# A change to a kernel

A Trainium2 kernel in raw Bass. Each change is traced through the code before it is run; then its result is given, and at the end why.

## The inputs

From the reference program:

~~~python
D_MODEL = 1024
BATCH = 1
SEQ = 512
DEPTH = 1
CTX_LEN = 256
GRID_W = 64
N_SUBLAYERS = 3
D_FF = 2816
FFN_HALF = 0.5
GLA_HEADS = 4
GLA_DK = 64
GLA_DV = 128
GLA_GATE_RANK = 16
GLA_GATE_NORMALIZER = 16.0
HGRN_HEADS = 4
HGRN_DK = 128
HGRN_DV = 128
GLA_QK = GLA_HEADS * GLA_DK
GLA_V = GLA_HEADS * GLA_DV
HGRN_K = HGRN_HEADS * HGRN_DK
HGRN_V = HGRN_HEADS * HGRN_DV
MIX_WIDTH = GLA_V + HGRN_V
IN_SPLITS = (GLA_QK, GLA_QK, GLA_V, GLA_V, GLA_GATE_RANK, GLA_GATE_RANK, HGRN_K, HGRN_K, HGRN_K, HGRN_V, HGRN_V)
IN_WIDTH = sum(IN_SPLITS)
CHUNK = 32
LN_EPS = 1e-5
NORM_EPS = 1e-6
POS_THETA = 10000.0
DN_ALPHA = (2.0 * DEPTH) ** 0.25
DN_BETA = (8.0 * DEPTH) ** -0.25
kernel_name = "hybrid_gla_hgrn2_dit_layer"
_drawn_inputs = setup_inputs
def setup_inputs(seed: int = 0) -> dict:
    key = jax.random.key(seed)
    ks = jax.random.split(key, 24)
    f32 = jnp.float32
    def w(k, shape, fan_in, scale=1.0):
        return jax.random.normal(k, shape, f32) * (scale * fan_in ** -0.5)
    def noise(k, shape, scale):
        return jax.random.normal(k, shape, f32) * scale
    n_mod = 3 * N_SUBLAYERS
    return {
        "x": jax.random.normal(ks[0], (BATCH, SEQ, D_MODEL), f32),
        "c": jax.random.normal(ks[1], (BATCH, D_MODEL), f32),
        "ctx": jax.random.normal(ks[2], (BATCH, CTX_LEN, D_MODEL), f32),
        "c_ctx": jax.random.normal(ks[3], (D_MODEL,), f32),
        "w_ada": w(ks[4], (DEPTH, D_MODEL, n_mod * D_MODEL), D_MODEL, 0.5),
        "b_ada": noise(ks[5], (DEPTH, n_mod * D_MODEL), 0.02),
        "ln_gain": 1.0 + noise(ks[6], (DEPTH, N_SUBLAYERS, D_MODEL), 0.05),
        "ln_bias": noise(ks[7], (DEPTH, N_SUBLAYERS, D_MODEL), 0.02),
        "ffn1_w_in": w(ks[8], (DEPTH, D_MODEL, 2 * D_FF), D_MODEL),
        "ffn1_w_out": w(ks[9], (DEPTH, D_FF, D_MODEL), D_FF, DN_BETA),
        "w_mix_in": w(ks[10], (DEPTH, D_MODEL, IN_WIDTH), D_MODEL),
        "gla_a2_fwd": w(ks[11], (DEPTH, GLA_GATE_RANK, GLA_QK), GLA_GATE_RANK),
        "gla_a2_bwd": w(ks[12], (DEPTH, GLA_GATE_RANK, GLA_QK), GLA_GATE_RANK),
        "gla_a_bias_fwd": noise(ks[13], (DEPTH, GLA_QK), 0.1),
        "gla_a_bias_bwd": noise(ks[14], (DEPTH, GLA_QK), 0.1),
        "hgrn_lb_logits": noise(ks[15], (2, DEPTH + 1, HGRN_K), 0.1),
        "gla_norm_gain": 1.0 + noise(ks[16], (DEPTH, GLA_DV), 0.05),
        "hgrn_norm_gain": 1.0 + noise(ks[17], (DEPTH, HGRN_DV), 0.05),
        "w_mix_out": w(ks[18], (DEPTH, MIX_WIDTH, D_MODEL), MIX_WIDTH, DN_BETA),
        "ffn2_w_in": w(ks[19], (DEPTH, D_MODEL, 2 * D_FF), D_MODEL),
        "ffn2_w_out": w(ks[20], (DEPTH, D_FF, D_MODEL), D_FF, DN_BETA),
    }
def setup_inputs(seed=0):
    import zlib
    import numpy as np
    out = dict(_drawn_inputs(seed))
    spreads = {}
    factors = {'ctx': 7.275,
     'c_ctx': 8.0,
     'b_ada': 5.222,
     'gla_a2_fwd': 3.587,
     'gla_a_bias_fwd': 8.0,
     'gla_a_bias_bwd': 8.0,
     'hgrn_lb_logits': 8.0,
     'gla_norm_gain': 8.0,
     'hgrn_norm_gain': 8.0}
    for name, (base, spread) in spreads.items():
        noise = np.random.default_rng([zlib.crc32(name.encode()), seed]).standard_normal(out[name].shape)
        drawn = base * np.exp(spread * noise) if base else spread * noise
        out[name] = jnp.asarray(drawn.astype(out[name].dtype))
    for name, factor in factors.items():
        out[name] = (out[name] * factor).astype(out[name].dtype)
    return out
~~~

## The kernel

This version passes the check below. Parts that the changes do not touch are left out, as marked.

~~~python
from contextlib import ExitStack
import concourse.bass as bass
from concourse import mybir
F32 = mybir.dt.float32
F32R = mybir.dt.float32r
I32 = mybir.dt.int32
ALU = mybir.AluOpType
ACT = mybir.ActivationFunctionType
P = 128
D = 1024
KT = D // P
FF = 2816
CTX, SEQ = 256, 512
TOK = CTX + SEQ
TT = TOK // 128
TC, TL = CTX // P, SEQ // P
CHUNK = 32
CPT = P // CHUNK
HALF = 64
NH = SEQ // HALF
W = 512
ALPHA = 2.0 ** 0.25
C_GQ, C_GK, C_GV, C_GG, C_LR = 0, 256, 512, 1024, 1536
C_RQ, C_RFF, C_RFB, C_RI, C_RG = 1568, 2080, 2592, 3104, 3616
R_BADA, R_GBIAS, R_LB, R_GAIN, R_C = 0, 72, 76, 92, 96
N_CONST, N_ROWS = 94, 112
SLOT = 8 * 256
ADA_FIRST, ADA_BLOCKS, ADA_SLOTS = 8, 36, 6
ADA_SEQ = [0, 4, 1, 5, 2, 6, 3, 7] + list(range(8, ADA_BLOCKS))
GROUPS = [("G", 0), ("G", 1), ("H", 0), ("H", 1), ("H", 2), ("H", 3)]
# ... lines 31 to 37 stand in the diff
    kind, n = GROUPS[g]
    return ((2 * n, 0, 64), (2 * n + 1, 64, 64)) if kind == "G" else ((n + 4, 0, 128),)
def weight_jobs():
    jobs = []
    def ffn(tag):
        for part, tiles in enumerate(FFN_PARTS[tag]):
            jobs.extend((tag, "in", part, j) for j in range(tiles))
            jobs.extend((tag, "out", part, half, s) for half in range(2) for s in range(len(OUT_STEPS[tiles])))
    ffn("L1")
    ffn("C")
    jobs.extend(("V", v, ab) for v in range(2) for ab in range(2))
    jobs.append(("LR",))
    for g, (kind, _) in enumerate(GROUPS):
        jobs.extend(("mix", g, name) for name in (("q", "gate0", "k", "gate1") if kind == "G" else
                                                  ("q", "f0", "gate0", "f1")))
    jobs.extend(("early", ks) for ks in range(2))
    jobs.extend((("mo", 1, 0), ("mo", 0, 1), ("mo", 1, 1)))
    ffn("L2")
    return jobs
JOBS = weight_jobs()
JOB = {key: i for i, key in enumerate(JOBS)}
def last_out_job(key):
    tag, part, half, _ = key
    return JOB["mo", half, 1] if tag == "M" else JOB[tag, "out", part, half, len(OUT_STEPS[FFN_PARTS[tag][part]]) - 1]
L2_FIRST = JOB["L2", "in", 0, 0]
def slot_of(i):
    if i < L2_FIRST:
        return 2 if JOBS[i] == ("mo", 1, 1) else i % 2
    return ((L2_FIRST + 1) % 2, L2_FIRST % 2, 2)[(i - L2_FIRST - 1) % 3] if i > L2_FIRST else 3
USES = [sum(slot_of(j) == slot_of(i) for j in range(i)) for i in range(len(JOBS))]
L1_JOBS = [i for i, key in enumerate(JOBS) if key[0] == "L1"]
# ... lines 69 to 92 left out
STAT = counted([("pre", "lat", 0, i) for i in range(TL)] + [("pre", "ctx", 0, i) for i in range(TC)]
               + [("post", "lat", 0, i) for i in range(TL)] + [("pre", "lat", 1, i) for i in range(TL)]
               + [(what, "ctx", 1 if what == "pre" else 0, i) for what in ("post", "pre") for i in range(TC)]
               + [(what, "lat", 2 if what == "pre" else 1, p + i) for p in (0, 2) for what in ("post", "pre")
# ... lines 97 to 104 left out
def std_counts():
    out, n = {}, 0
    batches = [[("pre", "lat", 0, i)] for i in range(TL)]
    batches += [[("pre", "ctx", 0, i) for i in range(TC)]]
    batches += [[("post", "lat", 0, i) for i in range(TL)], [("pre", "lat", 1, i) for i in range(TL)]]
# ... lines 110 to 116 left out
def build(nc, t, out):
    with ExitStack() as ctx:
# ... lines 119 to 125 left out
        xl = sb("xl", [P, TL, D])
# ... lines 127 to 138 left out
        mv = sb("mv", [P, TL + TC, 2])
        std = sb("std", [P, TL + TC])
        rstd = sb("rstd", [P, TL + TC])
# ... lines 142 to 198 left out
        first_xn = xn[:, :], hfull0[:, :, :].rearrange("p a b -> p (a b)")
        with ExitStack() as s2:
            v_raw, v_hi, v_lo, beside = [], [], [], []
            for kind, (dst, dt) in (("raw", (v_raw, F32)), ("hi", (v_hi, F32R)), ("lo", (v_lo, F32R))):
                for s in range(2):
                    dst.append(sb(f"half_{kind}{s}", [P, SLOT // 2], dt, s2))
                    beside.append(sb(f"beside_{kind}{s}", [P, SLOT // 2], F32, s2))
            X0, L, K, EX = (b[:, 0:TOK] for b in beside[0:4])
            CS = [b[:, TOK:TOK + CTX] for b in beside[0:2]]
            B, C = (beside[4][:, i * SEQ:(i + 1) * SEQ] for i in range(2))
            Q = [beside[5][:, i * SEQ:(i + 1) * SEQ] for i in range(2)]
            def per_direction(d):
                return (sb(f"tail{d}", [P, TOK], F32, s2), sb(f"tail_u{d}", [P, 3 * P], F32, s2),
                        sb(f"kinv{d}", [P, SEQ], F32, s2), sb(f"qdec{d}", [P, SEQ], F32, s2),
                        sb(f"qstate{d}", [P, SEQ], F32, s2))
            set0 = per_direction(0)
            attT = [sb(f"attT{d}", [P, TL, P], F32, s2) for d in range(2)]
            ktok = sb("ktok", [P, 5, P], F32, s2)
            St = sb("state", [P, TL, P], F32, s2)
            sb("unused", [P, 256], F32, s2)
            mT = sb("mT", [P, KT, SEQ], F32, s2)
            vtok = sb("vtok", [P, TT, D], F32, s2)
            set1 = per_direction(1)
            gates = [sb(f"gate{i}", [P, SEQ], F32, s2) for i in range(4)]
            lr = sb("lr", [96, TOK], F32R, s2)
            SQ = sb("squares", [P, SEQ], F32, s2)
        TAIL, TAILU, KINV, QDEC, QST = zip(set0, set1)
        TAILX = [TAIL[d][:, CTX:TOK] for d in range(2)]
        second_att = mT[:, 6, :].rearrange("p (a b) -> p a b", b=P)
        gate_dram = nc.dram_tensor("gate_rows", (4, KT, P), F32, kind="Internal").ap()
        ps = ctx.enter_context(nc.psum_tensor("ps", [P, 8, W], F32))
# ... lines 230 to 236 stand in the diff
        def stat_col(what, i):
            return i if what == "lat" else TL + i
        def is_last(q):
            return q >= PRE["lat", 2, 0]
        def gate_spread(queue, n, tiles_before):
            queue.wait_ge(s_gate_row, 16 * (n + 1))
            queue.wait_ge(s_yev, tiles_before)
            row = gate_dram[n:n + 1].rearrange("o k c -> o (k c)")
            queue.dma_start(gate_b[:, :], row.broadcast_to([P, D])).then_inc(s_gate, 16)
        def h_full(q):
            i = q - PRE["lat", 2, 0]
            return (between_h[i - 1] if i > 0 else hfull0)[:, :, :]
        def x_norm(q):
            return (between_xn if is_last(q) and (q - PRE["lat", 2, 0]) % 2 else xn)[:, :]
        def hidden_bank(tag, part, j):
            return {("L2", 0, 2): 6, ("L1", 0, 2): 4}.get((tag, part, j), 2 * (j % 2))
        def turn_banks(q):
            if is_last(q):
                return (0, 1) if q == PRE["lat", 2, 1] else (4, 5)
            if PRE["lat", 1, 0] <= q < PRE["ctx", 1, 0]:
                return (4, 5) if (q - PRE["lat", 1, 0]) % 2 == 0 else (6, 7)
            return (5, 6) if q < PRE["lat", 1, 0] else (6, 7)
        def ada_slot(m):
            return ada_slots[m % ADA_SLOTS if m < ADA_FIRST else 0]
        def tokens_of(tag):
            return (SEQ, CTX) if tag == "C" else (0, SEQ)
        def hidden_of(tag):
            return {"L1": hid_lat, "C": hid_ctx, "L2": hid_last}[tag]
        def h_cols(q):
            what, _, i = list(PRE)[q]
            c0 = (0 if what == "lat" else SEQ) + i * P
# ... lines 268 to 340 left out
        s_fxn = sem("first_tokens_normalized")
        s_fturned = sem("first_tokens_turned")
        s_xnT = sem("first_turned_tokens_taken")
        s_fada = sem("first_ada_products_done")
        s_frow = sem("first_ada_rows_taken")
        s_fpair = sem("first_ada_pair_turned")
        s_fout = sem("first_ada_pair_evacuated")
# ... lines 348 to 468 left out
        def _(sp):
# ... lines 470 to 506 left out
            def tokens(i):
                sp.dma_start(xl[:, i, :], t["x"][i * P:(i + 1) * P, :]).then_inc(s_x[i], 16)
# ... lines 509 to 556 left out
            for i in range(TL):
                sp.wait_ge(s_xnew, POST["lat", 2, i] + 1)
                sp.dma_start(out[i * P:(i + 1) * P, :], xl[:, i, :]).then_inc(s_out, 16)
            sp.wait_ge(s_out, 16 * TL)
        @block.gpsimd
        def _(pool):
# ... lines 563 to 572 left out
            def positions(i):
                pool.wait_ge(s_x[i], 16)
                pool.wait_ge(s_pcol, 16)
                nc.gpsimd.tensor_tensor(xl[:, i, W:D], xl[:, i, W:D], pcol[:, :], ALU.add).then_inc(s_pos, 1)
# ... lines 577 to 609 left out
            def state_queries(g, d):
# ... lines 611 to 614 left out
                nc.gpsimd.tensor_tensor(QST[d][:, :].rearrange("p (n c) -> p n c", c=HALF),
                                        QDEC[d][:, :].rearrange("p (n c) -> p n c", c=HALF),
                                        fq[d][:, :].unsqueeze(2).to_broadcast([P, NH, HALF]), ALU.mult
# ... lines 618 to 637 left out
        def _(act):
# ... lines 639 to 656 left out
            def std_of(what, stream, s, a, b):
                act.wait_ge(s_stat, STAT[what, stream, s, b - 1] + 1)
                c = stat_col(stream, 0)
                nc.scalar.activation(std[:, c + a:c + b], mv[:, c + a:c + b, 1], ACT.Sqrt, bias=eps_ln[:, :]
                                     ).then_inc(s_std, 1)
            def centred_std(what, stream, s, i):
                c, n = stat_col(stream, i), STAT[what, stream, s, i]
                act.wait_ge(s_stat, n + 1)
                nc.scalar.activation(between_sq[:, :], x_of(stream, i), ACT.Square, bias=mv[:, c, 0:1], scale=-1.0,
                                     accum_out=mv[:, c, 1:2]).then_inc(s_sum, 1)
                act.wait_ge(s_sum, n - STAT["post", "ctx", 0, 0] + 1)
                nc.scalar.activation(std[:, c:c + 1], mv[:, c, 1:2], ACT.Sqrt, bias=eps_ln[:, :], scale=1.0 / D
# ... lines 669 to 695 left out
            def ffn(tag):
# ... lines 697 to 699 left out
                for part, tiles in enumerate(FFN_PARTS[tag]):
                    for j in range(tiles):
# ... lines 702 to 707 left out
                        if tag == "C" and b in (5, 17):
                            std_of(*(("post", "lat", 0) if b == 5 else ("pre", "lat", 1)), 0, TL)
# ... lines 710 to 719 left out
            def between(tag, b):
                if tag == "L1":
                    if b == 4:
                        std_of("pre", "ctx", 0, 0, TC)
# ... lines 724 to 728 left out
                    if b == 9:
                        gate_spread(act, 0, 0)
                if tag == "C":
                    if b in (18, 20, 22, 24):
                        modulate(PRE["lat", 1, (b - 18) // 2], 0, 4)
                    if b in (19, 21, 23, 25):
                        modulate(PRE["lat", 1, (b - 19) // 2], 4)
                        high_part(PRE["lat", 1, (b - 19) // 2])
                    if b == 26:
                        nc.scalar.preload_act_table_set("sqrt_and_others")
                    if b == 3:
                        gate_row(1)
                    if b == 4:
                        gate_spread(act, 1, Y["L1", 1, 1, TL - 1] + 1)
                        gate_row(2)
                if tag == "L2" and b == 8:
                    gate_row(3)
                if tag == "L2" and b == 9:
                    gate_spread(act, 3, Y["M", 0, 1, 3] + 1)
            act.dma_start(prow[:, :], t["k_prow"]).then_inc(s_prow, 16)
            act.dma_start(ident[:, :], t["k_ident"]).then_inc(s_prow, 16)
            for row, n, name in ((R_C, 8, "c"), (R_C + 8, 8, "c_ctx")):
                act.dma_start(rows[row:row + n, :], t[name]).then_inc(s_crow, 16)
            for row, n, name in ((R_GBIAS, 2, "gla_a_bias_fwd"), (R_GBIAS + 2, 2, "gla_a_bias_bwd")):
                act.dma_start(rows[row:row + n, :], t[name]).then_inc(s_const, 16)
            act.wait_ge(s_ccols, 1)
            act.wait_ge(s_czero, 1)
            nc.scalar.activation(c_cols[:, :, 0:2].rearrange("p k v -> p v k"),
                                 cols[:, R_C:R_C + 16].rearrange("p (v k) -> p v k", v=2), ACT.Silu
                                 ).then_inc(s_silu_c, 1)
            nc.scalar.preload_act_table_set("sqrt_and_others")
# ... lines 760 to 766 stand in the diff
                act.wait_ge(s_nb, i + 1)
                if i >= 2:
                    act.wait_ge(s_fturned, i - 1)
                nc.scalar.activation(first_xn[i % 2], xl[:, i, :], ACT.Identity, bias=std[:, i:i + 1], scale=rstd[:, i:i + 1]
                                     ).then_inc(s_fxn, 1)
            def first_weights_hi(j, pair):
                raw, hi, _ = weights(j)
                c = slice(512 * pair, 512 * (pair + 1))
                if j == 2:
                    act.wait_ge(s_third[pair], 32)
                else:
                    act.wait_ge(s_w[pair], 64)
                nc.scalar.activation(hi[:, c], raw[:, c], ACT.Copy).then_inc(s_whi[j] if pair < 3 else s_hi[slot_of(j)], 1)
            std_of("pre", "lat", 0, 0, 1)
            first_normalize(0)
            std_of("pre", "lat", 0, 1, 2)
            first_normalize(1)
# ... lines 784 to 792 stand in the diff
            for pair in range(4):
                if pair:
                    first_weights_hi(0, pair)
                    first_weights_hi(1, pair)
                act.wait_ge(s_scale, pair + 1)
                for k in (2 * pair, 2 * pair + 1):
                    if k >= 2:
                        act.wait_ge(s_hk, k - 1)
                    nc.scalar.activation(mod_k[:, k % 2, :], xnT[:, k, :], ACT.Identity, bias=mods[:, KT + k, 0:1],
                                         scale=scale1[:, k, 0:1]).then_inc(s_fmod, 1)
                    act.wait_ge(s_fmod, k + 1)
                    nc.scalar.activation(h_hi[:, k, 0:SEQ], mod_k[:, k % 2, :], ACT.Copy).then_inc(s_fhi, 1)
                if pair == 0:
                    first_weights_hi(1, 0)
            act.wait_ge(s_six, 1)
            for pair in range(3):
                first_weights_hi(2, pair)
            wait_done(0)
            first_weights_hi(2, 3)
            act.wait_ge(s_lbd, 1)
            nc.scalar.activation(small[:, 16:32], small[:, 16:32], ACT.Exp).then_inc(s_lbe, 1)
            act.wait_ge(s_zero, 8)
            ffn("L1")
            ffn("C")
            for i in range(TC):
                centred_std("post", "ctx", 0, i)
            for i in range(TC):
                centred_std("pre", "ctx", 1, i)
            for i in range(TC):
                modulate(PRE["ctx", 1, i])
                high_part(PRE["ctx", 1, i])
            nc.scalar.preload_act_table_set("natural_log_exp_and_others")
# ... lines 825 to 1017 left out
            centred_std("pre", "lat", 2, 0)
            centred_std("pre", "lat", 2, 1)
# ... lines 1020 to 1026 left out
            centred_std("pre", "lat", 2, 2)
            centred_std("pre", "lat", 2, 3)
# ... lines 1029 to 1033 left out
            for i in range(TL):
                std_of("post", "lat", 2, i, i + 1)
        @block.vector
        def _(dve):
# ... lines 1038 to 1044 left out
            def split_lo(i):
# ... lines 1046 to 1054 left out
                nc.vector.tensor_tensor(lo, raw, hi.bitcast(F32), ALU.subtract).then_inc(s_lo[s], 1)
            def gate_weights(i):
# ... lines 1057 to 1062 left out
                nc.vector.tensor_tensor(raw, raw, gate, ALU.mult).then_inc(s_gated, 1)
            def ada_sums(m):
                dve.wait_ge(s_ada_loaded, 16 * (m - ADA_FIRST + 1))
                dve.wait_ge(s_silu_c, 1)
                ins = nc.vector.tensor_scalar(ada_row[:, :], ada_block[:, 0, :], c_cols[:, 0, 0:1], None, ALU.mult)
                for k in range(1, KT):
                    link(ins)
                    ins = nc.vector.scalar_tensor_tensor(out=ada_row[:, :], in0=ada_block[:, k, :], scalar=c_cols[:, k, 0:1],
                                                         in1=ada_row[:, :], op0=ALU.mult, op1=ALU.add)
# ... lines 1072 to 1084 left out
            def statistics(what, stream, s, i):
# ... lines 1086 to 1089 left out
                nc.vector.bn_aggr(mv[:, c, :], stats[:, :]).then_inc(s_stat, 1)
                dve.wait_ge(s_stat, STAT[what, stream, s, i] + 1)
            def half_statistics(i, h):
                dve.wait_ge(s_yev, Y["L2", 1, h, i] + 1)
                ins = nc.vector.bn_stats(last_stats[:, i, 6 * h:6 * h + 6], xl[:, i, h * W:(h + 1) * W])
                if h:
                    link(ins)
                    nc.vector.bn_aggr(mv[:, i, :], last_stats[:, i, :]).then_inc(s_stat, 1)
                    dve.wait_ge(s_stat, STAT["post", "lat", 2, i] + 1)
            def reciprocal_std(what, stream, s, i):
                c = stat_col(stream, i)
                dve.wait_ge(s_std, STD[what, stream, s, i])
                link(nc.vector.reciprocal(rstd[:, c:c + 1], std[:, c:c + 1]))
            def normalize(stream, s, i):
                q, c, x = PRE[stream, s, i], stat_col(stream, i), x_of(stream, i)
                reciprocal_std("pre", stream, s, i)
                if q:
                    dve.wait_ge(s_turned, q - 1 if is_last(q) else q)
                else:
                    dve.wait_ge(s_fturned, TL)
                nc.vector.tensor_scalar(x_norm(q), x, mv[:, c, 0:1], rstd[:, c:c + 1], ALU.subtract, ALU.mult
                                        ).then_inc(s_xn, 1)
            def low_part(q):
                dve.wait_ge(s_hhi, q + 1)
                nc.vector.tensor_tensor(h_lo[:, :, h_cols(q)], h_full(q), h_hi[:, :, h_cols(q)].bitcast(F32),
                                        ALU.subtract).then_inc(s_h, 1)
            def post_center(stream, s, i):
                c, x = stat_col(stream, i), x_of(stream, i)
                dve.wait_ge(s_gb, 32 * (s + 1))
                link(nc.vector.scalar_tensor_tensor(out=x, in0=x, scalar=mv[:, c, 0:1], in1=gain_b[:, :],
                                                    op0=ALU.subtract, op1=ALU.mult))
            def post_scale(stream, s, i):
                c, x = stat_col(stream, i), x_of(stream, i)
                reciprocal_std("post", stream, s, i)
                nc.vector.scalar_tensor_tensor(out=x, in0=x, scalar=rstd[:, c:c + 1], in1=bias_b[:, :],
                                               op0=ALU.mult, op1=ALU.add).then_inc(s_xnew, 1)
                dve.wait_ge(s_xnew, POST[stream, s, i] + 1)
            def add_output(key, gate):
# ... lines 1128 to 1135 left out
                if key[:3] != ("L2", 1, 1):
                    link(nc.vector.tensor_tensor(bank, bank, gate_b[:, half * W:(half + 1) * W], ALU.mult))
                if tag in ("C", "M"):
                    c = stat_col("ctx" if tag == "C" else "lat", i)
                    ins = nc.vector.scalar_tensor_tensor(out=x, in0=x, scalar=ALPHA, in1=bank, op0=ALU.mult, op1=ALU.add,
                                                         accum_out=sums[:, c, half:half + 1])
                elif part == 0:
                    ins = nc.vector.scalar_tensor_tensor(out=x, in0=x, scalar=ALPHA, in1=bank, op0=ALU.mult, op1=ALU.add)
# ... lines 1144 to 1146 left out
            def post_mean(tag, stream, i):
                c = stat_col(stream, i)
                dve.wait_ge(s_yev, Y[tag, 0, 1, i] + 1)
                nc.vector.tensor_scalar(mv[:, c, 0:1], sums[:, c, 0:1], sums[:, c, 1:2], 1.0 / D, ALU.add, ALU.mult
                                        ).then_inc(s_stat, 1)
            def post_norm(stream, s, i):
                c, x = stat_col(stream, i), x_of(stream, i)
                reciprocal_std("post", stream, s, i)
                post_center(stream, s, i)
                nc.vector.scalar_tensor_tensor(out=x, in0=x, scalar=rstd[:, c:c + 1], in1=bias_b[:, :],
                                               op0=ALU.mult, op1=ALU.add, accum_out=sums[:, c, 2:3]).then_inc(s_xnew, 1)
                dve.wait_ge(s_xnew, POST[stream, s, i] + 1)
                nc.vector.tensor_scalar(mv[:, c, 0:1], sums[:, c, 2:3], 1.0 / D, None, ALU.mult).then_inc(s_stat, 1)
# ... lines 1160 to 1165 left out
            def ffn(tag, gate):
# ... lines 1167 to 1170 left out
                for part, tiles in enumerate(FFN_PARTS[tag]):
                    for j in range(tiles):
# ... lines 1173 to 1181 left out
                        nc.vector.tensor_tensor(hf, ps[:, hidden_bank(tag, part, j) + 1, 0:n], hf, ALU.mult).then_inc(s_hf, 1)
                        dve.wait_ge(s_hidhi, idx + 1)
                        nc.vector.tensor_tensor(hid_lo[:, j, :], hf, hid_hi[:, j, :].bitcast(F32), ALU.subtract
# ... lines 1185 to 1204 left out
                                        post_center("lat", 2, tile)
                                        post_scale("lat", 2, tile)
# ... lines 1207 to 1217 left out
            def between(tag, b):
                if tag == "L1":
                    if b == 3:
                        dve.wait_ge(s_ctx, 32)
                        for i in range(TC):
                            statistics("pre", "ctx", 0, i)
# ... lines 1224 to 1230 left out
                if tag == "C":
# ... lines 1232 to 1239 left out
                    if 13 <= b <= 16:
                        statistics("pre", "lat", 1, b - 13)
# ... lines 1242 to 1245 left out
            def first_add(i):
                dve.wait_ge(s_x[i], 16)
                dve.wait_ge(s_posps, i + 1)
                link(nc.vector.tensor_tensor(xl[:, i, 0:W], ps[:, i, :], xl[:, i, 0:W], ALU.add))
            def first_statistics(i):
                dve.wait_ge(s_pos, i + 1)
                statistics("pre", "lat", 0, i)
            def first_scale(i):
                reciprocal_std("pre", "lat", 0, i)
                nc.vector.tensor_scalar(std[:, i:i + 1], mv[:, i, 0:1], rstd[:, i:i + 1], -1.0, ALU.mult, ALU.mult
                                        ).then_inc(s_nb, 1)
            def first_weights_lo(j, pair):
                raw, hi, lo = weights(j)
                c = slice(512 * pair, 512 * (pair + 1))
                if pair < 3:
                    dve.wait_ge(s_whi[j], pair + 1)
                else:
                    dve.wait_ge(s_hi[slot_of(j)], USES[j] + 1)
                ins = nc.vector.tensor_tensor(lo[:, c], raw[:, c], hi[:, c].bitcast(F32), ALU.subtract)
                if pair == 3:
                    ins.then_inc(s_lo[slot_of(j)], 1)
                elif j < 2:
                    ins.then_inc(s_wlo[j], 1)
            def first_rows(pair):
                for m in (2 * pair, 2 * pair + 1):
                    dve.wait_ge(s_fada, m + 1)
                    if pair:
                        dve.wait_ge(s_fpair, pair)
                    nc.vector.tensor_copy(first_row[:, (m % 2) * 256:(m % 2 + 1) * 256], first_row_ps[m % 2]
                                          ).then_inc(s_frow, 1)
            def first_modulation(pair):
                dve.wait_ge(s_fpair, pair + 1)
                dst = mods[:, 0:16, :].rearrange("p (u b j) v -> p u b j v", u=2, b=4)[:, :, pair, :, :]
                bias = cols[:, 0:16].rearrange("p (u b j) -> p u b j", u=2, b=4)[:, :, pair, :]
                nc.vector.tensor_tensor(dst, first_ada_ps[pair], bias.unsqueeze(3).to_broadcast([P, 2, 2, 2]), ALU.add
                                        ).then_inc(s_fout, 1)
                dve.wait_ge(s_fout, pair + 1)
                nc.vector.tensor_scalar(scale1[:, 2 * pair:2 * pair + 2, :], mods[:, 2 * pair:2 * pair + 2, :], 1.0, None,
                                        ALU.add).then_inc(s_scale, 1)
            def first_low(k):
                dve.wait_ge(s_fhi, k + 1)
                nc.vector.tensor_tensor(h_lo[:, k, 0:SEQ], mod_k[:, k % 2, :], h_hi[:, k, 0:SEQ].bitcast(F32), ALU.subtract
                                        ).then_inc(s_hk, 1)
            dve.wait_ge(s_prow, 32)
            link(nc.vector.tensor_tensor(quad_sum[:, :], ident[:, 0:2], ident[:, CHUNK:CHUNK + 2], ALU.add))
            link(nc.vector.tensor_tensor(quad_sum[:, :], quad_sum[:, :], ident[:, 2 * CHUNK:2 * CHUNK + 2], ALU.add))
            nc.vector.tensor_tensor(quad_sum[:, :], quad_sum[:, :], ident[:, 3 * CHUNK:3 * CHUNK + 2],
                                    ALU.add).then_inc(s_quad, 1)
            first_add(0)
            dve.wait_ge(s_ccols_ps, 1)
            nc.vector.tensor_copy(cols[:, R_C:N_ROWS], cols_ps[:, R_C:N_ROWS]).then_inc(s_ccols, 1)
            first_statistics(0)
            for i in range(1, TL):
                first_add(i)
                first_scale(i - 1)
                if i == 2:
# ... lines 1302 to 1308 stand in the diff
            nc.vector.tensor_copy(hi[:, 0:512], raw[:, 0:512]).then_inc(s_whi[0], 1)
            dve.wait_ge(s_cols, 1)
            for pair in range(4):
                first_modulation(pair)
                first_weights_lo(0, pair)
                if pair:
# ... lines 1315 to 1324 stand in the diff
            ex = small[:, 16:32].rearrange("p (d l h) -> p d l h", d=2, l=2)
            dve.wait_ge(s_cols, 1)
            link(nc.vector.tensor_tensor(lb[:, :, :], lg[:, :, 0, :], lg[:, :, 1, :], ALU.max))
            nc.vector.tensor_tensor(ex[:, :, 0, :], lg[:, :, 0, :], lb[:, :, :], ALU.subtract)
            nc.vector.tensor_tensor(ex[:, :, 1, :], lg[:, :, 1, :], lb[:, :, :], ALU.subtract).then_inc(s_lbd, 1)
            dve.wait_ge(s_ones, 16)
            for d in range(2):
                src, dst = (ident[:, :], tri[:, d, :]) if d == 0 else (ident[:, ::-1], tri[:, d, ::-1])
                ins = nc.vector.tensor_tensor_scan(dst, ones[:, :], src, 0.0, ALU.mult, ALU.add)
            link(ins)
            nc.vector.tensor_copy(amask[:, :, :], tri[:, :, :]).then_inc(s_tri, 1)
            dve.wait_ge(s_lbe, 1)
            link(nc.vector.tensor_tensor(lb1[:, :, :], ex[:, :, 0, :], ex[:, :, 1, :], ALU.add))
            link(nc.vector.reciprocal(lb1[:, :, :], lb1[:, :, :]))
            link(nc.vector.tensor_tensor(lb[:, :, :], ex[:, :, 0, :], lb1[:, :, :], ALU.mult))
            link(nc.vector.tensor_scalar(lb1[:, :, :], lb[:, :, :], -1.0, 1.0, ALU.mult, ALU.add))
            ffn("L1", ("lat", 0))
            ffn("C", ("ctx", 0))
            for i in range(TC):
                post_norm("ctx", 0, i)
            normalize("ctx", 1, 0)
            normalize("ctx", 1, 1)
            for i in range(TC):
                low_part(PRE["ctx", 1, i])
            for v in range(2):
                for ab in range(2):
                    split_lo(JOB["V", v, ab] + 2)
                if v == 0:
                    dve.wait_ge(s_a2, 96)
                    for d in range(2):
                        nc.vector.tensor_copy(a2[d][:, :], SQ[0:96, d * 256:(d + 1) * 256]).then_inc(s_a2hi, 1)
                    dve.wait_ge(s_a2hi, 2)
                    for d in range(2):
                        nc.vector.tensor_tensor(a2[d][32:64, :], SQ[32:64, d * 256:(d + 1) * 256],
                                                a2[d][32:64, :].bitcast(F32), ALU.subtract).then_inc(s_a2split, 1)
            dve.wait_ge(s_lrhi, 1)
            nc.vector.tensor_tensor(lr[64:96, CTX:TOK], ps[64:96, 0, :], lr[64:96, CTX:TOK].bitcast(F32), ALU.subtract)
            nc.vector.tensor_tensor(lr[64:96, 0:CTX], ps[64:96, 1, 0:CTX], lr[64:96, 0:CTX].bitcast(F32), ALU.subtract
# ... lines 1363 to 1367 left out
            def forget(g, d):
                n = GROUPS[g][1]
                dve.wait_ge(s_sig, FG[g, d] + 1)
                nc.vector.tensor_scalar(X0, X0, lb1[:, d, n:n + 1], lb[:, d, n:n + 1], ALU.mult, ALU.add).then_inc(s_f, 1)
                dve.wait_ge(s_f, FG[g, d] + 1)
                dve.wait_ge(s_tail, n2(g, d) - 1)
                nc.vector.tensor_scalar(K, X0, -1.0, 1.0, ALU.mult, ALU.add).then_inc(s_kf, 1)
# ... lines 1375 to 1380 left out
            def gla_log_decay(g, d):
# ... lines 1382 to 1384 left out
                nc.vector.tensor_tensor(L, EX, X0, ALU.subtract).then_inc(s_ld, 1)
            def scans(g, d):
# ... lines 1387 to 1393 left out
                nc.vector.tensor_tensor_scan(bx, smask[:, :], lx, 0.0, ALU.mult, ALU.add)
                one = ones[:, 0:1].to_broadcast([P, CTX - 1])
                src, dst = (L[:, 1:CTX][:, ::-1], CS[0][:, 0:CTX - 1][:, ::-1]) if d == 0 else (L[:, 0:CTX - 1], CS[1][:, 1:CTX])
                nc.vector.tensor_tensor_scan(dst, one, src, 0.0, ALU.mult, ALU.add).then_inc(s_scan, 1)
# ... lines 1398 to 1400 left out
                nc.vector.tensor_tensor(c3, b3, b3[:, :, mid:mid + 1].to_broadcast([P, NH, HALF]), ALU.subtract
# ... lines 1402 to 1406 left out
                nc.vector.tensor_tensor(EX[:, CTX:TOK].rearrange("p (n c) -> p n c", c=HALF),
                                        dn[d][:, :].unsqueeze(2).to_broadcast([P, NH, HALF]), c3, ALU.subtract
                                        ).then_inc(s_df, 1)
            def decayed(g, d):
                dve.wait_ge(s_q, g + 1)
                dve.wait_ge(s_eq, n2(g, d))
                nc.vector.tensor_tensor(QDEC[d][:, :], Q[g % 2], QDEC[d][:, :], ALU.mult).then_inc(s_qdec, 1)
# ... lines 1414 to 1418 left out
                nc.vector.tensor_tensor(KINV[d][:, :], K[:, CTX:TOK], KINV[d][:, :], ALU.mult).then_inc(s_kinv, 1)
            def tails(g, d):
                dve.wait_ge(s_ex, n2(g, d))
                nc.vector.tensor_tensor(TAIL[d][:, :], K, EX, ALU.mult).then_inc(s_tail, 1)
                dve.wait_ge(s_fac, n2(g, d))
                nc.vector.tensor_tensor(dec[d][:, :], fq[d][:, second_half(d)], fu[d][:, first_half(d)], ALU.mult
# ... lines 1425 to 1427 left out
                nc.vector.tensor_tensor(TAILU[d][:, :].rearrange("p (n c) -> p n c", c=HALF),
                                        TAILX[d][:, a * HALF:(a + 6) * HALF].rearrange("p (n c) -> p n c", c=HALF),
                                        fu[d][:, a:a + 6].unsqueeze(2).to_broadcast([P, 6, HALF]), ALU.mult
# ... lines 1431 to 1444 left out
            def states(g, d):
# ... lines 1446 to 1448 left out
                for step in range(TL):
                    u = ps[:, 5, step * P:(step + 1) * P]
                    if step == 0:
                        ins = nc.vector.tensor_scalar(St[:, 0, :], u, em[d][:, 0:1], None, ALU.mult)
                    else:
                        tile = order(d)[step - 1]
                        ins = nc.vector.scalar_tensor_tensor(out=St[:, step, :], in0=St[:, step - 1, :],
                                                             scalar=dec[d][:, tile:tile + 1], in1=u,
                                                             op0=ALU.mult, op1=ALU.add)
# ... lines 1458 to 1460 left out
            def merged(g):
                gcol = R_GAIN if GROUPS[g][0] == "G" else R_GAIN + 1
                for hd, _, _ in heads_of(g):
                    dve.wait_ge(s_rinv, hd + 1)
                    sq = mT[:, KT - 1, :] if hd in (1, 3) else SQ[:, :]
                    nc.vector.scalar_tensor_tensor(out=mT[:, hd, :], in0=ps[:, o_bank(g, hd), :],
                                                   scalar=cols[:, gcol:gcol + 1], in1=sq, op0=ALU.mult, op1=ALU.mult
# ... lines 1468 to 1470 left out
                    nc.vector.tensor_tensor(mT[:, hd, :], mT[:, hd, :], gates[hd % 4][:, :], ALU.mult).then_inc(s_m, 1)
            def hgrn_q(g):
                dve.wait_ge(s_ss, SILU[g, "q"] + 1)
                nc.vector.scalar_tensor_tensor(out=Q[g % 2], in0=Q[g % 2], scalar=128.0 ** -0.5, in1=ps[:, 2, :],
                                               op0=ALU.mult, op1=ALU.mult).then_inc(s_q, 1)
            def head_gate(g, name):
                buf = silu_buffer(g, name)
                dve.wait_ge(s_ss, SILU[g, name] + 1)
                nc.vector.tensor_tensor(buf, buf, ps[:, 2, :], ALU.mult).then_inc(s_gv, 1)
            def merged_lo(k):
                dve.wait_ge(s_mhi, k + 1)
                nc.vector.tensor_tensor(h_lo[:, k, 0:SEQ], mT[:, k, :], h_hi[:, k, 0:SEQ].bitcast(F32), ALU.subtract
# ... lines 1483 to 1613 left out
        def _(pe):
# ... lines 1615 to 1774 left out
                        gate_turn(0)
                if tag == "C":
                    if b in (18, 20, 22, 24):
                        turn(PRE["lat", 1, (b - 18) // 2])
                    if b in (3, 4):
                        gate_turn(b - 2)
                    if b == 18:
                        pe.wait_ge(s_gate_taken, 3)
                if tag == "L2" and b == 8:
                    pe.wait_ge(s_yev, Y["M", 0, 1, 2] + 1)
                    gate_turn(3)
            def first_ada(m):
                pe.wait_ge(s_ada_first[m % ADA_SLOTS], 16 * (m // ADA_SLOTS + 1))
                if m >= 2:
                    pe.wait_ge(s_frow, m - 1)
                for k in range(KT):
                    q0 = (k % CPT) * CHUNK
                    ins = nc.tensor.matmul(first_row_ps[m % 2][q0:q0 + CHUNK, :], c_cols[:, k, :], ada_slot(m)[:, k, :],
                                           start=k < CPT, stop=k >= KT - CPT)
                ins.then_inc(s_fada, 1)
            def first_pair_turn(pair):
                pe.wait_ge(s_quad, 1)
                pe.wait_ge(s_frow, 2 * pair + 2)
                pe.wait_ge(s_stat, STAT["pre", "lat", 0, TL - 1] + 1)
                if pair:
                    pe.wait_ge(s_xnT, TL)
                    pe.wait_ge(s_fout, pair)
                for u in range(2):
                    for j in range(2):
                        c = 256 * u + j * P
                        ins = nc.tensor.matmul(first_ada_ps[pair][:, u, j, :], first_row[:, c:c + P], quad_sum[:, :],
                                               start=True, stop=True)
# ... lines 1807 to 1816 stand in the diff
                i = JOB["L1", "in", 0, j]
                for k in ks:
                    if k < 6:
                        pe.wait_ge(s_wlo[j], k // 2 + 1)
                    else:
                        ready(i)
                    pe.wait_ge(s_hk, k + 1)
                    for u in range(2):
                        ins = project(i, 256, u * P, P, [(2 * j + u, 0, SEQ, 0)], k, k + 1)
                if ks[-1] == KT - 1:
                    ins.then_inc(s_done[slot_of(i)], 1)
                elif (j, ks[-1]) == (0, 5):
                    ins.then_inc(s_six, 1)
            def position_rows_of(i):
                for r in range(2):
                    ins = nc.tensor.matmul(ps[HALF * r:HALF * (r + 1), i, :], ident[0:8, 2 * i + r:2 * i + r + 1].to_broadcast([8, HALF]),
                                           prow[:, :], start=True, stop=True, skip_group_check=True)
                ins.then_inc(s_posps, 1)
            pe.wait_ge(s_czero, 1)
            for _ in range(5):
                nc.tensor.matmul(first_row_ps[0], c_cols[:, 0:4, :].rearrange("p a b -> p (a b)"),
                                 c_cols[:, :, :].rearrange("p a b -> p (a b)"), start=True, stop=True)
            pe.wait_ge(s_prow, 32)
            position_rows_of(0)
            pe.wait_ge(s_crow, 32)
            nc.tensor.transpose(cols_ps[:, R_C:N_ROWS], rows[R_C:N_ROWS, :], ident[R_C:N_ROWS, R_C:N_ROWS]
                                ).then_inc(s_ccols_ps, 1)
            for i in range(1, TL):
                position_rows_of(i)
            pe.wait_ge(s_const, 16 * 6)
            pe.wait_ge(s_ccols, 1)
            nc.tensor.transpose(cols_ps[:, 0:N_CONST], rows[0:N_CONST, :], ident[0:N_CONST, 0:N_CONST]).then_inc(s_cols_ps, 1)
            first_turn(0)
            pe.wait_ge(s_silu_c, 1)
            first_ada(0)
            first_turn(1)
# ... lines 1853 to 1870 stand in the diff
            ffn("L1")
            pe.wait_ge(s_h, PRE["ctx", 0, TC - 1] + 1)
            ffn("C")
            for v in range(2):
                a_b = [JOB["V", v, ab] for ab in range(2)]
                for tiles in (range(TC, TT), range(TC)):
                    for ab, i in enumerate(a_b):
                        hi, lo = (x.rearrange("p (k c) -> p k c", c=W) for x in weights(i)[1:])
                        ready(i)
                        for tile in tiles:
                            bank = tile - TC if tile >= TC else TL + tile
                            if ab == 0:
                                if tile >= TC:
                                    pe.wait_ge(s_h, PRE["lat", 1, TL - 1] + 1)
                                else:
                                    pe.wait_ge(s_h, PRE["ctx", 1, tile] + 1)
                                if v:
                                    pe.wait_ge(s_vev, bank + 1)
                                elif tile >= TC:
                                    pe.wait_ge(s_yev, Y["C", 0, bank // 2, bank % 2] + 1)
                            c0 = (tile - TC) * P if tile >= TC else SEQ + tile * P
                            for k in range(4):
                                ins = product(ps[:, bank, :], h_hi[:, 4 * ab + k, c0:c0 + P], h_lo[:, 4 * ab + k, c0:c0 + P],
                                              hi[:, k, :], lo[:, k, :], ab + k == 0, ab + k == 4)
                            if tile == TC - 1:
                                ins.then_inc(s_done[slot_of(i)], 1)
                            elif ab:
                                ins.then_inc(s_v, 1)
                            if v == 0 and ab and tile in (TC, TC + 1):
                                turn(PRE["ctx", 1, tile - TC])
            LAT, CX = (0, 0, SEQ, 0), (1, SEQ, CTX, 0)
# ... lines 1902 to 2204 left out
~~~

## The check

Each version is built for the chip and then run in the instruction-level simulator with its race detector on. The run must end, and the outputs must be finite and agree with the reference within bounds. A version can fail by a data race, a semaphore race, a deadlock, NaN or inf, wrong values, a read of memory that it has not written, or a refusal by the build. The simulator fills memory that was never written with NaN and refuses most reads of bytes that still belong to an earlier tile. The race detector takes semaphore waits and drains, with what follows from them, as order. Queue order serves between TensorE's matmuls and transposes, except in the row-tile case below; on another engine it does not order a compute instruction's write after an earlier compute instruction's read, whatever the distance. It also counts as data races, when nothing orders them, two engines on one PSUM bank and 32-partition quadrant, reads included; two matmuls from different row tiles of one tiling mode into one bank and quadrant; and two Pool instructions in which different Q7 cores both read or both write the same 16 partitions, the cores being counted from each operand's start partition. A wait on an engine's compute instruction covers its earlier compute instructions. Most reads of SBUF or PSUM bytes last written under another tensor's name are refused, padding included.

## Change 1, to the kernel above

~~~diff
--- before.py
+++ after.py
@@ -31,7 +31,7 @@
 FFN_PARTS = {"L1": (11, 11), "C": (22,), "L2": (11, 11)}
 OUT_STEPS = {11: (3, 4, 4), 22: (4, 4, 4, 4, 3, 3)}
 LAST_ORDER = [(0, 0), (0, 1), (0, 2), (0, 3), (1, 0), (1, 1), (2, 0), (2, 1), (1, 2), (2, 2), (1, 3), (2, 3)]
-FIRST_TURN = (5, 0)
+FIRST_TURN = (5, 0, 2, 5)
 HALF_BANKS = {"L": ((2, 3, 0, 1), (5, 6, 4, 2)), "C": ((0, 1), (2, 3))}
 BIG = 1e30
 def heads_of(g):
@@ -230,7 +230,8 @@
         ada_row_ps = ps[:, 7, 0:256]
         ada_ps = ps[:, 7, 256:260].rearrange("p (a b) -> p a b", b=2)
         first_row_ps = [ps[:, b, 0:256] for b in (7, 4)]
-        first_ada_ps = [ps[:, b, 0:8].rearrange("p (u a b) -> p u a b", u=2, b=2) for b in (3, 5, 5, 5)]
+        first_ada_ps = [ps[:, b, c:c + 8].rearrange("p (u a b) -> p u a b", u=2, b=2)
+                        for b, c in ((4, 384), (5, 0), (5, 0), (5, 0))]
         cols_ps = ps[:, 4, 256:256 + N_ROWS]
         def x_of(what, i):
             return xl[:, i, :] if what == "lat" else xc[:, i, :]
@@ -760,7 +761,7 @@
             act.wait_ge(s_zero, 1)
             def take_turned(i):
                 act.wait_ge(s_fturned, i + 1)
-                b = FIRST_TURN[i % 2]
+                b = FIRST_TURN[i]
                 nc.scalar.activation(xnT[:, :, i * P:(i + 1) * P], ps[:, b:b + 2, :].rearrange("p a (b c) -> p (a b) c", c=P),
                                      ACT.Copy).then_inc(s_xnT, 1)
             def first_normalize(i):
@@ -784,9 +785,8 @@
             take_turned(0)
             std_of("pre", "lat", 0, 2, 3)
             first_normalize(2)
+            std_of("pre", "lat", 0, 3, 4)
             take_turned(1)
-            std_of("pre", "lat", 0, 3, 4)
-            first_normalize(3)
             take_turned(2)
             take_turned(3)
             act.wait_ge(s_xnT, TL)
@@ -1302,7 +1302,10 @@
                     dve.wait_ge(s_cols_ps, 1)
                     nc.vector.tensor_copy(cols[:, 0:N_CONST], cols_ps[:, 0:N_CONST]).then_inc(s_cols, 1)
                 first_statistics(i)
-            first_scale(TL - 1)
+            reciprocal_std("pre", "lat", 0, TL - 1)
+            dve.wait_ge(s_fturned, TL - 2)
+            nc.vector.tensor_scalar(first_xn[1], xl[:, TL - 1, :], mv[:, TL - 1, 0:1], rstd[:, TL - 1:TL], ALU.subtract, ALU.mult
+                                    ).then_inc(s_fxn, 1)
             first_rows(0)
             dve.wait_ge(s_w[0], 64)
             raw, hi, _ = weights(0)
@@ -1315,10 +1318,10 @@
                     first_weights_lo(1, pair)
                 first_low(2 * pair)
                 first_low(2 * pair + 1)
+                if pair == 0:
+                    first_weights_lo(1, 0)
                 if pair < 3:
                     first_rows(pair + 1)
-                if pair == 0:
-                    first_weights_lo(1, 0)
             for pair in range(4):
                 first_weights_lo(2, pair)
             lg = cols[:, R_LB:R_LB + 16].rearrange("p (d l h) -> p d l h", d=2, l=2)
@@ -1807,10 +1810,10 @@
                 ins.then_inc(s_fpair, 1)
             def first_turn(i):
                 pe.wait_ge(s_fxn, i + 1)
-                if i >= 2:
-                    pe.wait_ge(s_xnT, i - 1)
+                if i == 3:
+                    pe.wait_ge(s_xnT, 1)
                 for k in range(KT):
-                    ins = nc.tensor.transpose(ps[:, FIRST_TURN[i % 2] + k // 4, (k % 4) * P:(k % 4 + 1) * P],
+                    ins = nc.tensor.transpose(ps[:, FIRST_TURN[i] + k // 4, (k % 4) * P:(k % 4 + 1) * P],
                                               first_xn[i % 2][:, k * P:(k + 1) * P], ident[:, :])
                 ins.then_inc(s_fturned, 1)
             def first_products(j, *ks):
@@ -1853,18 +1856,20 @@
             pe.wait_ge(s_cols, 1)
             first_ada(1)
             first_turn(2)
+            first_turn(3)
             first_pair_turn(0)
-            first_turn(3)
-            for pair in range(3):
+            first_ada(2)
+            first_products(0, 0, 1)
+            first_ada(3)
+            first_products(1, 0)
+            first_pair_turn(1)
+            first_products(1, 1)
+            for pair in (1, 2):
                 first_ada(2 * pair + 2)
                 first_ada(2 * pair + 3)
-                if pair == 0:
-                    first_products(0, 0, 1)
-                    first_pair_turn(1)
-                else:
-                    first_products(0, 2 * pair)
-                    first_pair_turn(pair + 1)
-                    first_products(0, 2 * pair + 1)
+                first_products(0, 2 * pair)
+                first_pair_turn(pair + 1)
+                first_products(0, 2 * pair + 1)
                 first_products(1, 2 * pair, 2 * pair + 1)
             first_products(0, 6, 7)
             first_products(1, 6, 7)
~~~

### Trace

1. Hunks, in order.
- `FIRST_TURN = (5, 0, 2, 5)`: tile i turns into banks 5-6, 0-1, 2-3, 5-6.
- `first_ada_ps[0]` moves from bank 3 columns 0:8 to bank 4 columns 384:392; pairs 1-3 stay in bank 5.
- `take_turned` indexes `FIRST_TURN[i]`.
- ACT: `std_of(...3,4)` now precedes `take_turned(1)`; `first_normalize(3)` is gone.
- DVE: `first_scale(3)` becomes `reciprocal_std`, a wait on `s_fturned`, and a `tensor_scalar` into `first_xn[1]` that increments `s_fxn`.
- DVE: `first_weights_lo(1, 0)` goes before `first_rows(1)`.
- PE `first_turn`: only i == 3 waits, on `s_xnT` 1.
- PE order: turn 3 before pair turn 0, then ada(2), products(0,0,1), ada(3), products(1,0), pair turn 1, products(1,1); pairs 1 and 2 loop as before.

2. Turn 1 and turn 2 over the position banks. `first_add(i)` reads bank i on DVE. Turn 1 writes banks 0-1 after `s_fxn` 2, so after `first_normalize(1)`, which waited `s_nb` 2. That is `first_scale(1)`, issued in trip i=2 after `first_add(2)`. Turn 2 writes banks 2-3 after `s_fxn` 3, hence `s_nb` 3, which is `first_scale(2)` in trip i=3. Does that cover the read of bank 3? The body is `first_add(i)` then `first_scale(i - 1)`, so `first_add(3)` is earlier on DVE and is covered. Removing the `s_xnT` wait for i=2 leaves nothing open, since banks 2-3 hold no turned tile.

3. Turn 3 rewrites banks 5-6, last read by `take_turned(0)`. `pe.wait_ge(s_xnT, 1)` can be met only by the first ACT take, because ACT issues the takes in order 0, 1, 2, 3. The other takes read banks 0-1, 2-3 and 5-6, each behind `s_fturned` i+1.

4. `s_fxn` now has two producers: ACT for 0, 1, 2 and DVE for 3. Could PE's wait for 3 be met by the DVE increment before ACT's third? The DVE instruction follows `reciprocal_std("pre", "lat", 0, 3)`, which waits for the fourth `s_std`. ACT issues that `std_of` directly after `first_normalize(2)`, and a wait on an engine's compute instruction covers its earlier compute instructions. So the DVE increment always comes fourth. Placing `std_of` after `first_normalize(2)` fixes the order; no semaphore race here.

5. Buffer `first_xn[1]` (a view of `hfull0`). ACT wrote it for tile 1 and turn 1 read it. `dve.wait_ge(s_fturned, TL - 2)` is 2, so both turns 0 and 1 are complete. The new instruction reads `xl[:, 3, :]`; its low half is linked in `first_add(3)`, its high half was awaited through `s_pos` 4. `mv[:, 3, 0:1]` was awaited at the end of `statistics`, and `rstd[:, 3:4]` is linked. Operands are fp32 SBUF, the two pointer scalars share a dtype, and the shape is [128,1024] both ways. The value (x - mean) * rstd equals x * rstd + (-mean * rstd). The later writer of `xn` waits `s_fturned` TL, still reached.

6. `s_nb` now reaches 3. Its printed waits are in `first_normalize` for i = 0, 1, 2, needing 1, 2, 3. `std[:, 3]` is no longer overwritten with the negative product, and no printed reader wants that value.

7. Bank 4 sharing. `first_row_ps[1]` is columns 0:256, `cols_ps` is 256:368, the new pair is 384:392: disjoint columns, one bank. Pair turn 0 uses start=True with M=128, clearing the bits in all quadrants. Is any group open? ada(1) ended with its stop flags, and its row must have been read: `pe.wait_ge(s_frow, 2 * pair + 2)` is 2, covering both copies. The `cols_ps` read precedes `s_cols`, awaited before ada(1). So PE does not write bank 4 beside a DVE read here.

8. The reverse direction: DVE `first_modulation(0)` reads bank 4 after `s_fpair` 1. The next PE writer of bank 4 is ada(3), whose own wait is `s_frow` 2, already true. Is the read ordered before it? Between them stands `first_products(0, 0, 1)`, which waits `s_hk` 1 and 2. Those come from `first_low(0)` and `first_low(1)`, issued on DVE after `first_modulation(0)`, so the read is done. ada(2) sits earlier but writes bank 7, whose row 0 copy is covered by `s_frow`. This is the reason for the split order.

9. Later trips. `first_rows(1)` waits `s_fada` 3, 4 and `s_fpair` 1, then reads banks 7 and 4. PE meanwhile does products(1,0) in banks 2-3, then pair turn 1, waiting `s_frow` 4, `s_xnT` 4, `s_fout` 1, and writing bank 5; turned tile 3 has been taken. ada(4) waits `s_frow` 3 (bank 7), ada(5) waits 4 (bank 4). Last trip: ada(6) waits 5, ada(7) waits 6, pair turn 3 waits `s_frow` 8 and `s_fout` 3.

10. Product banks. j=0 uses banks 0-1, j=1 uses 2-3. k=0 waits `s_hk` 1, which follows ACT's modulation after `s_xnT` TL, so the takes of banks 0-3 are complete. No matmul outside these groups now starts in banks 0-3 while they are open. Every k from 0 to 7 appears once for each j: (0,1),(2),(3),(4),(5),(6,7) and (0),(1),(2,3),(4,5),(6,7). `s_six` still fires at (0,5).

11. Deadlock. PE products(1,0) needs `s_wlo[1]` 1, before pair turn 1. DVE reaches `first_weights_lo(1, 0)` after `first_low(1)`; it needs `s_whi[1]` 1, which ACT gives after mods 0 and 1, independent of rows. Then `first_rows(1)` needs `s_fada` 4, and PE's ada(3) needs only products(0,0,1), fed by the lows. Earlier: PE turn 3 needs DVE's normalized tile, which needs `s_fturned` 2 and `s_std` 4; ACT reaches that std after `first_normalize(2)`, which needs `s_fturned` 1. `first_rows(0)` then needs ada 0 and 1, issued before turn 2. No cycle.

12. Weighing. No fault was found. The riskiest new access is DVE's read of bank 4 columns 384:392 against ada(3), closed by `pe.wait_ge(s_hk, k + 1)` inside `first_products(0, 0, 1)`; next is the shared `s_fxn`, closed through `s_std`. Lines left out could still hold a reader of `s_nb` or of bank 4. The forecast is that the version passes.

Verdict before the run: it passes the check (chance of passing: 91 in 100).

### Result

The version passed the check.

## Why change 1 passed

A near version failed with a data race:

~~~text
PsumBankConflict: PSUM bank conflict (core 0): DVE READ(ps) and the earlier PE WRITE(ps) both use PSUM bank 7, partitions 0-31, and nothing orders them: the earlier instruction is PE instruction #72 and engine DVE is only synchronized with PE instructions through #67.
Prior Instruction I-4718 :  PE Matmult out=[dt.float32@ps_set+3584:[[4096, 32], [1, 256]]] in=[dt.float32@ada_block2_set+1024:[[2048, 128], [1, 256]], dt.float32@c_cols_set+128:[[256, 128], [1, 32]]] start_tensor_calc=False stop_tensor_calc=True tile_size=(128, 32) tile_position=(0, 0) 
[cut]
~~~

From that version to this one:

~~~diff
--- before.py
+++ after.py
@@ -232,5 +232,5 @@
         first_row_ps = [ps[:, b, 0:256] for b in (7, 4)]
         first_ada_ps = [ps[:, b, c:c + 8].rearrange("p (u a b) -> p u a b", u=2, b=2)
-                        for b, c in ((7, 256), (5, 0), (5, 0), (5, 0))]
+                        for b, c in ((4, 384), (5, 0), (5, 0), (5, 0))]
         cols_ps = ps[:, 4, 256:256 + N_ROWS]
         def x_of(what, i):
~~~

In the new PE order `first_ada(2)` follows `first_pair_turn(0)` at once. Its wait, `pe.wait_ge(s_frow, m - 1)`, needs only 1, already met, and does not cover `first_modulation(0)`'s read of `first_ada_ps[0]`. `first_ada(2)` writes `first_row_ps[0]`, bank 7.

The near version kept pair 0 at `(7, 256)`, in that bank. The message's output offset 3584 is 7 × 512. Its input offsets 1024 and 128 are 4 × 256 and 4 × 32, so the matmul is k = 4 of `first_ada(2)`, the fifth after the pair turn: 67 + 5 = 72. #67 is thus the instruction behind `s_fpair`. The message does not name the DVE instruction; it is likely the `tensor_tensor` of `first_modulation(0)`.

With `(4, 384)` the next bank 4 writer is `first_ada(3)`. Before it stands `first_products(0, 0, 1)`, whose `pe.wait_ge(s_hk, k + 1)` needs `first_low(0)` and `first_low(1)`, issued on DVE after that read.

The deciding rule is in the message and in the Trainium skill's PSUM page: two engines on one bank and quadrant must be ordered, even at disjoint columns.

On a chip. No chip run of this version is shown, and a pass in the simulator leaves that open.

The trace in hindsight. Steps 7 and 8 decided it: the first shows `s_frow` 2 covering the row copies before the pair turn writes bank 4, the second orders the modulation's read before `first_ada(3)` through `s_hk`. Step 8 also saw that `first_ada(2)` uses bank 7, exactly where the near version fails. The run reports no race on the shared `s_fxn` (step 4), no conflict on bank 4 and no deadlock (step 11), in the simulator only. Step 12 left open unseen readers of `s_nb` or bank 4; the pass reveals no fault from them.

To carry over. When matmuls are moved ahead of another engine's PSUM read, list the next TensorE writer of that whole bank, disjoint columns included, and find a wait before it that follows the read.
